# A change to a kernel

A Trainium2 kernel in raw Bass. Each change is traced through the code before it is run; then its result is given, and at the end why.

## The inputs

From the reference program:

~~~python
D_MODEL = 1024
BATCH = 1
SEQ = 256
DEPTH = 2
GRID_W = 64
CTX_LEN = 256
HEAD_DIM = 64
N_BRANCH = 4
BRANCH_W = 256
A_WIDTH = 256
NA_HEADS = 4
NA_WIN_R = 8
NA_WIN_C = 16
GQA_Q_HEADS = 4
GQA_KV_HEADS = 2
GQA_GROUP = GQA_Q_HEADS // GQA_KV_HEADS
Q_BLOCK = 128
ROPE_THETA = 10000.0
RWKV_HEADS = 4
RW = RWKV_HEADS * HEAD_DIM
LORA_W = 64
LORA_A = 64
LORA_G = 128
RW_SHIFT = 3 * RW + LORA_W + LORA_A
D_FF = 2816
NORM_EPS = 1e-6
LN_X_EPS = 64e-5
COLS_A = 3 * A_WIDTH
COLS_NA = 3 * NA_HEADS * HEAD_DIM
COLS_GQA = (GQA_Q_HEADS + 2 * GQA_KV_HEADS) * HEAD_DIM
COLS_RW = RW_SHIFT + LORA_G
D_IN = COLS_A + COLS_NA + COLS_GQA + COLS_RW
kernel_name = 'hybrid_parallel_dit_block'
_drawn_inputs = setup_inputs
def setup_inputs(seed: int = 0) -> dict:
    key = jax.random.key(seed)
    ks = iter(jax.random.split(key, 40))
    L = DEPTH
    D = D_MODEL
    def nrm(shape, scale):
        return jax.random.normal(next(ks), shape, jnp.float32) * scale
    def unif(shape, lo, hi):
        return jax.random.uniform(next(ks), shape, jnp.float32, lo, hi)
    return {
        'x': nrm((BATCH, SEQ, D), 1.0),
        'c': nrm((BATCH, D), 1.0),
        'ctx': nrm((BATCH, CTX_LEN, D), 1.0),
        'c_ctx': nrm((D,), 1.0),
        'ada_w': nrm((L, D, 6 * D), 0.5 * D ** -0.5),
        'ada_b': nrm((L, 6 * D), 0.02),
        'norm_mix_pre': 1.0 + nrm((L, D), 0.02),
        'norm_mix_post': 1.0 + nrm((L, D), 0.02),
        'norm_ffn_pre': 1.0 + nrm((L, D), 0.02),
        'norm_ffn_post': 1.0 + nrm((L, D), 0.02),
        'w_in': nrm((L, D, D_IN), D ** -0.5),
        'conv_a': nrm((L, 3, A_WIDTH), 3 ** -0.5),
        'na_bias': nrm((L, NA_HEADS, 2 * NA_WIN_R - 1, 2 * NA_WIN_C - 1), 0.1),
        'q_norm': 1.0 + nrm((L, HEAD_DIM), 0.02),
        'k_norm': 1.0 + nrm((L, HEAD_DIM), 0.02),
        'rw_mu': unif((L, 2, RW_SHIFT), 0.0, 1.0),
        'rw_w0': unif((L, 2, RW), -6.5, -1.5),
        'rw_w2': nrm((L, 2, LORA_W, RW), 0.1 * LORA_W ** -0.5),
        'rw_a0': nrm((L, 2, RW), 0.1),
        'rw_a2': nrm((L, 2, LORA_A, RW), 0.5 * LORA_A ** -0.5),
        'rw_kk': 0.85 + nrm((L, RW), 0.05),
        'rw_ka': 1.0 + nrm((L, RW), 0.05),
        'rw_rk': nrm((L, RWKV_HEADS, HEAD_DIM), 0.1),
        'rw_g2': nrm((L, LORA_G, RW), LORA_G ** -0.5),
        'rw_ln_w': 1.0 + nrm((L, RW), 0.02),
        'rw_ln_b': nrm((L, RW), 0.02),
        'w_branch': nrm((L, N_BRANCH, BRANCH_W, D), BRANCH_W ** -0.5),
        'w_gate': nrm((L, D, N_BRANCH * D), D ** -0.5),
        'b_gate': nrm((L, N_BRANCH * D), 0.02),
        'w_o': nrm((L, D, D), D ** -0.5),
        'ffn_up': nrm((L, D, 2 * D_FF), D ** -0.5),
        'ffn_conv': nrm((L, 3, 2 * D_FF), 3 ** -0.5),
        'ffn_down': nrm((L, D_FF, D), D_FF ** -0.5),
    }
def setup_inputs(seed=0):
    import zlib
    import numpy as np
    out = dict(_drawn_inputs(seed))
    spreads = {}
    factors = {'norm_mix_pre': 3.723,
     'norm_mix_post': 6.622,
     'norm_ffn_pre': 4.966,
     'norm_ffn_post': 6.781,
     'na_bias': 57.782,
     'q_norm': 33.364,
     'k_norm': 28.719,
     'rw_w2': 57.715,
     'rw_a0': 8.0,
     'rw_kk': 30.665,
     'rw_ka': 4.247,
     'rw_ln_w': 64.0,
     'rw_ln_b': 64.0,
     'b_gate': 8.0}
    for name, (base, spread) in spreads.items():
        noise = np.random.default_rng([zlib.crc32(name.encode()), seed]).standard_normal(out[name].shape)
        drawn = base * np.exp(spread * noise) if base else spread * noise
        out[name] = jnp.asarray(drawn.astype(out[name].dtype))
    for name, factor in factors.items():
        out[name] = (out[name] * factor).astype(out[name].dtype)
    return out
~~~

## The kernel

This version passes the check below. Parts that the changes do not touch are left out, as marked.

~~~python
from contextlib import ExitStack
import numpy as np
import concourse.bass as bass
from concourse import mybir
F32 = mybir.dt.float32
F32R = mybir.dt.float32r
ALU = mybir.AluOpType
ACT = mybir.ActivationFunctionType
AX = mybir.AxisListType.X
P = 128
LAYERS = 2
DM = 1024
KT = DM // P
# ... lines 14 to 38 left out
Z_ORDER = [12, 13, 14, 15] + list(range(12)) + list(range(16, 24))
# ... lines 40 to 71 left out
SLOT_N = 256
SPLIT = 3
# ... lines 74 to 117 left out
def modulation_jobs(blocks):
    jobs = []
    for n, b in enumerate(blocks):
        jobs.append(("mod",) + b)
        if n:
            jobs.append(("modt",) + blocks[n - 1])
    return jobs + [("modt",) + blocks[-1]]
CHUNK_FILL = {0: range(1, 7), 1: range(1, 6)}
PREP_STEP = {0: dict(shift=1, key=3, low0=5, low1=6, rest=8, decay=10, root=11, keys=10, pair0=12, pair1=13),
             1: dict(shift=0, key=1, low0=2, low1=3, rest=4, decay=5, root=6, keys=5, pair0=6, pair1=7)}
MOD_FIRST = [(0, n) for n in range(8)]
MOD_FIRST_ORDER = [n for q in range(4) for n in (q, 4 + q)]
MOD_BEFORE = [(0, n) for n in range(8, 24)] + [(1, n) for n in range(8)]
MOD_AFTER = [(1, n) for n in range(8, 24)]
def fill_plan():
    def chunks(l):
        return [("chunk", l, d, c) for d in range(2) for c in CHUNK_FILL[l]]
    plan = {}
# ... lines 136 to 143 stand in the diff
        for n, p in enumerate(points):
            last = n == len(points) - 1
# ... lines 146 to 151 stand in the diff
    elif n == 2:
        own = [("tok", l, d, "k", p) for p in range(2)] + [("ta", l, d, p) for p in range(2)]
    else:
        own = [("xv", l, d, n - 3), ("tok", l, d, "b", n - 3)]
    if d == 1:
        return own
    return own + {1: [("wl", l, 1, 0), ("al", l, 1, 0)], 3: [("wl", l, 1, 1), ("al", l, 1, 1)],
                  4: [("kss", l, 1, 0), ("kss", l, 1, 1)]}.get(n, [])
# ... lines 160 to 166 stand in the diff
            jobs += [("z", l, t)]
            jobs += [(k, l, i) for k, at in (("qss", 5), ("qsw", 14), ("vt", 17)) if n == at for i in range(3)]
        n = len(attention_units(l))
        for i in range(0, n + 2, 2):
            if i < n:
                jobs += [("S", l, i), ("S", l, i + 1)]
            if i >= 2:
                jobs += [("T", l, i - 2), ("T", l, i - 1)]
            if i // 2 == PREP_STEP[l]["low0"]:
                jobs += [("wl", l, 0, 0), ("al", l, 0, 0), ("kss", l, 0, 0), ("kss", l, 0, 1)]
            if i // 2 == PREP_STEP[l]["low1"]:
                jobs += [("wl", l, 0, 1), ("al", l, 0, 1)]
            jobs += [("gate", l) + t for t in gates_in_step(l, i // 2)]
            jobs += FILL.get(("att", l, i), [])
            if i >= 2:
                jobs += [("PV", l, i - 2), ("PV", l, i - 1)]
        for d in range(2):
            jobs += [(k, l, d, p) for p in range(2) for k in ("LM1", "ln")]
            jobs += [("bon", l, d, p) for p in range(2)]
            jobs += [("tok", l, d, "v", p) for p in range(2)]
            for n, z in enumerate(LEVELS):
                jobs += [(k, l, d, z, p) for k in ("sx", "tt") for p in range(2)]
                jobs += LEVEL_EXTRA(l, d, n)
                jobs += [("sy", l, d, z, p) for p in range(2)]
            jobs += [("tt", l, d, 2 * LEVELS[-1], p) for p in range(2)]
            jobs += [(k, l, d, p) for k in ("u0", "at") for p in range(2)]
            for c in range(NCH):
                extra = FILL.get(("chunk", l, d, c), [])
                if c:
                    jobs += [("cu", l, d, c)] + [j for j in extra if j[0] == "mod"]
                if c < NCH - 1:
                    jobs += [("ch", l, d, c)] + [j for j in extra if j[0] == "modt"]
            jobs += [(k, l, d, p) for k in ("y1", "y23") for p in range(2)]
        jobs += [("mean", l, p) for p in range(2)]
        for J in range(4):
            for i in GATE_ORDER:
                kinds = ("br",) if i in GATE_EARLY else ("gate", "br")
# ... lines 204 to 211 stand in the diff
        jobs += [("ss", l, 3)] + FILL.get(("end", l, 0), [])
    return {name: g for g, name in enumerate(jobs)}
JOB = job_list()
MOD_NO = {job[1:]: n for n, job in enumerate(j for j in JOB if j[0] == "mod")}
PAIRED = {"LM1", "LM2", "ln", "sx", "sy", "xv", "u0", "ta", "at", "cu", "y1", "y23"}
def bank_plan():
    place, release, needs = {}, {}, {}
    owner, count, g = [None] * NBANK, [0] * NBANK, 0
    early = list(JOB)[:JOB["z", 0, Z_ORDER[0]]]
    for name in early:
        k = NBANK - 2 + JOB[name] % 2
# ... lines 223 to 230 left out
        g += g % n
        k = g % NBANK
        place[name] = k
        needs[name] = {owner[x] for x in range(k, k + n)} - {None}
        count[k] += 1
        release[name] = (k, count[k])
        owner[k:k + n] = [release[name]] * n
        g += n
    return place, release, needs
PLACE, RELEASE, NEEDS = bank_plan()
# ... lines 241 to 247 stand in the diff
        return [(("w_in", l, job[2] // 2), job[2] % 2)]
    if k == "gate":
        return [(("gate", l, job[2] // 2, job[3]), job[2] % 2)]
    if k == "wo":
        return [(("w_o", l, job[2] // 2), job[2] % 2)]
    if k == "up":
        return [(("up", l, job[2] // 2, job[3]), job[2] % 2)]
    if k == "down":
        return [(("down", l, job[2], q), 0) for q in range(3)]
    return []
# ... lines 258 to 263 stand in the diff
            if half is not None:
                halves[(raw, half)] = len(halves)
                half_job.append(job)
    return slots, last_job, halves, half_job
SLOT, LAST_JOB, HALF, HALF_JOB = streams_of_weights()
HALVES = list(HALF)
def half_slot(m):
    return m if m < FIRST else m % SPLIT
def half_before(m):
    return m - FIRST if m < FIRST + SPLIT else m - SPLIT
def half_no(job):
    return HALF[blocks_of(job)[0]]
def build(nc, a, out):
    ctx = ExitStack()
    with ctx:
        def sb(name, shape):
            return ctx.enter_context(nc.sbuf_tensor(name, shape, F32))
        def sem(name):
            return ctx.enter_context(nc.semaphore(name))
# ... lines 283 to 285 left out
        ring = sb("ring", [P, RING, KT, SLOT_N])
        cvec = sb("cvec", [P, KT, 2])
        mod = sb("mod", [P, LAYERS, 48, 2])
# ... lines 289 to 299 left out
        mrow = sb("mrow", [P, 2, SLOT_N])
# ... lines 301 to 306 left out
        def at(name, kb, shape, dtype=F32):
            return nc.alloc_sbuf_tensor_at(name, [P] + shape, dtype, offset=base + 1024 * kb)
# ... lines 309 to 316 left out
        WB = at("WB", 112, [2, KT, SLOT_N])
# ... lines 318 to 320 left out
        AR = at("AR", 80, [2, KT, T], F32R)
        OB = at("OB", 48, [KT, T])
        SQB = at("SQB", 64, [KT, T])
        H2 = at("H2", 100, [2, KT, T], F32R)
        UA = at("UA", 16, [2, 20, T], F32R)
        UB = at("UB", 156, [2, FT - 20, T], F32R)
        CU = at("CU", 96, [2, T])
        F = at("F", 100, [KT, T])
        SQF = at("SQF", 116, [KT, T])
        whi_at = [132, 136, 140, 112, 116, 120]
        wlo_at = [144, 148, 152, 156, 160, 164]
# ... lines 332 to 337 stand in the diff
        def K(name, n=P):
            return con[:, CON[name]:CON[name] + n]
        def vc(l, name, i=0, n=1):
            o = l * NVEC + VEC[name] + i
            return vec[:, o:o + n]
        Ef = E
        def view(f, o, *dims):
            n = int(np.prod(dims))
            v = f[:, o:o + n]
            if len(dims) == 2:
                return v.rearrange("p (a b) -> p a b", a=dims[0])
# ... lines 349 to 398 left out
        vec_in = sem("vec_in")
        root_ready = sem("root_ready")
        gains_ready = sem("gains_ready")
        ln_root = sem("ln_root")
        w_used = sem("w_used")
        lora_in = sem("lora_in")
        small_in = [sem("small_in0"), sem("small_in1")]
        x_in = [sem("x_in0"), sem("x_in1")]
        g2_in = sem("g2_in")
        x_saved = sem("x_saved")
        wb_in = sem("wb_in")
# ... lines 410 to 415 stand in the diff
        c_zero = sem("c_zero")
        silu_c = sem("silu_c")
        hi_done = sem("hi_done")
        lo_done = sem("lo_done")
        h_hi = sem("h_hi")
        h_saved = [sem("h_saved0"), sem("h_saved1")]
        h_back = [sem("h_back0"), sem("h_back1")]
        gate_saved = [sem("gate_saved0"), sem("gate_saved1")]
        gate_back = [sem(f"gate_back{J}") for J in range(4)]
        gate_ready = sem("gate_ready")
        p_sum = sem("p_sum")
# ... lines 427 to 435 left out
        acc_lo = sem("acc_lo")
# ... lines 437 to 490 left out
        def done_at(name):
            return JOB[name] + 1
        def filled(eng, name):
            eng.wait_ge(mm_done, done_at(name))
# ... lines 495 to 507 left out
        def added(l, j, i):
            return 24 * l + 6 * (j // 2) + 2 * (GATE_ORDER.index(i) - 1) + j % 2 + 1
        def early_no(l, j, i):
            return 16 * l + GATE_TILES.index((j, i))
# ... lines 512 to 517 left out
        def _(sp):
            def ada_first(n):
                o = MOD_FIRST_ORDER.index(n)
                if o >= FIRST_SLOTS:
                    sp.wait_ge(mm_done, done_at(("mod", 0, MOD_FIRST_ORDER[o - FIRST_SLOTS])))
                sp.dma_start(ada[:, o % FIRST_SLOTS, :, :],
                             a["ada_w"][0, :, n * SLOT_N:(n + 1) * SLOT_N].rearrange("(k p) n -> p k n", p=P))\
                  .then_inc(ada_in[o % FIRST_SLOTS], 16)
            sp.dma_start(cvec[:, :, :], a["cs"].rearrange("(k p) s -> p k s", p=P)).then_inc(c_in, 16)
            sp.dma_start(con[:, 0:NCON_EARLY], a["const"][:, 0:NCON_EARLY]).then_inc(const_early, 16)
            for x in range(2):
                sp.dma_start(X[:, 4 * x:4 * x + 4, :],
                             a["xin"][512 * x:512 * x + 512, :].rearrange("(k p) t -> p k t", p=P)).then_inc(x_in[x], 16)
            ada_first(0)
# ... lines 532 to 540 stand in the diff
                if n == FIRST // 2:
                    sp.dma_start(con[:, NCON_EARLY:NCON], a["const"][:, NCON_EARLY:NCON]).then_inc(const_in, 16)
                if n >= RING:
                    old = names[n - RING]
                    if (old, 0) in HALF:
                        sp.wait_ge(lo_done, max(HALF[(old, x)] for x in range(2) if (old, x) in HALF) + 1)
                    else:
                        sp.wait_ge(mm_done, done_at(LAST_JOB[old]))
                dst = ring[:, n % RING, :, :]
                if k == "ada":
                    src = a["ada_w"][l, :, name[2] * SLOT_N:(name[2] + 1) * SLOT_N]
                elif k == "w_in":
                    src = a["w_in"][l, :, name[2] * SLOT_N:(name[2] + 1) * SLOT_N]
                elif k == "gate":
                    o = name[3] * DM + name[2] * SLOT_N
                    src = a["w_gate"][l, :, o:o + SLOT_N]
                elif k == "w_o":
                    src = a["w_o"][l, :, name[2] * SLOT_N:(name[2] + 1) * SLOT_N]
                elif k == "up":
                    o = name[3] * DFF + name[2] * SLOT_N
                    src = a["ffn_up"][l, :, o:o + SLOT_N]
# ... lines 562 to 565 left out
                sp.dma_start(dst, src.rearrange("(k p) n -> p k n", p=P)).then_inc(w_in_slot[n % RING], 16)
        @block.gpsimd
        def _(pool):
# ... lines 569 to 583 left out
            for l in range(LAYERS):
# ... lines 585 to 632 left out
                def to_chunk_end(d):
# ... lines 634 to 636 left out
                    for p in range(2):
                        pool.wait_ge(kap_done, 2 * it + p + 1)
                        if d == 1:
                            pool.wait_ge(mm_done, done_at(("tok", l, 0, "k", p)))
# ... lines 641 to 671 left out
                pool.wait_ge(mm_done, done_at(("PV", l, len(units) - 1)))
# ... lines 673 to 682 left out
                pool.wait_ge(mm_done, done_at(("tok", l, 1, "k", 1)))
# ... lines 684 to 689 left out
                pool.wait_ge(mm_done, done_at(("y23", l, 1, 1)))
                for x in range(2):
                    pool.wait_ge(gate_saved[x], 16 * 8 * (l + 1))
                for J in range(4):
                    if J >= 2:
                        pool.wait_ge(mm_done, done_at(("br", l, 2 * J - 3, 3)))
                    pool.dma_start(WB[:, J % 2, :, :],
                                   a["w_branch"][l, :, J * SLOT_N:(J + 1) * SLOT_N].rearrange("(k p) n -> p k n", p=P))\
                        .then_inc(wb_in, 16)
                    for jj in {0: (0,), 1: (1, 2, 3)}.get(J, ()):
                        for i in GATE_EARLY:
                            pool.dma_start(GB[:, i, 2 * jj:2 * jj + 2, c0:c1],
                                           gsave[i, SLOT_N * jj:SLOT_N * jj + SLOT_N, c0:c1].rearrange("(j p) t -> p j t", p=P))\
# ... lines 703 to 719 left out
        def _(act):
# ... lines 721 to 727 left out
            def norm_root(l, k):
                c0, c1 = cols(l) if k else (0, T)
                s = filled(act, ("ss", l, k))
                act.activation(rt[:, c0:c1], s[:, c0:c1], ACT.Ln, bias=eps[:, 0:1], scale=1.0 / DM)\
                   .then_inc(frees(("ss", l, k)), 1)
                emptied(act, ("ss", l, k))
                act.activation(rs[:, c0:c1], rt[:, c0:c1], ACT.Exp, scale=-0.5).then_inc(root_ready, 1)
            halves = [0]
            def split_until(n):
                while halves[0] < n:
# ... lines 738 to 741 left out
                    if m >= FIRST:
# ... lines 743 to 745 left out
                        else:
                            act.wait_ge(mm_done, done_at(HALF_JOB[half_before(m)]))
                    act.activation(whi[half_slot(m)][:, 0:kn, :],
                                   ring[:, SLOT[raw] % RING, 0:kn, P * half:P * half + P], ACT.Copy).then_inc(hi_done, 1)
                    halves[0] += 1
            def fill(point):
                for job in FILL.get(point, []):
                    if job[0] == "mod":
                        s = filled(act, job)
                        n = MOD_NO[job[1:]]
                        if n >= 2:
                            act.wait_ge(mm_done, done_at(("modt",) + rows[n % 2]))
                        rows[n % 2] = job[1:]
                        act.activation(mrow[:, n % 2, :], s[:, 0:SLOT_N], ACT.Copy).then_inc(frees(job), 1)
# ... lines 760 to 766 stand in the diff
                for i in range(KT + 1):
                    if i < KT:
                        act.wait_ge(h_half, 8 * no + i + 1)
                        for s in ss:
                            v = src[:, i, 256 * s:256 * s + 256]
                            ins = act.activation(v, v, ACT.Identity, bias=mod[:, l, shift + i, s:s + 1],
                                                 scale=amod[:, k, i, s:s + 1])
                        ins.then_inc(h_full, 1)
                    if i:
                        act.wait_ge(h_full, 8 * no + i)
# ... lines 777 to 787 left out
            def first_rows(i):
                act.wait_ge(first_gain, i // 2 + 1)
                act.wait_ge(h_half, i + 1)
                for x in range(2):
                    v = Z[:, i, 256 * x:256 * x + 256]
                    ins = act.activation(v, v, ACT.Identity, bias=mod[:, 0, i, x:x + 1], scale=amod[:, 0, i, x:x + 1])
# ... lines 794 to 797 left out
            fill(("start", 0, 0))
            for q in range(4):
# ... lines 800 to 802 left out
                first_high(2 * q + 1)
                if q < 3:
                    split_until(2 * q + 2)
                    fill(("start", 0, q + 1))
            for l in range(LAYERS):
                c0, c1 = cols(l)
                W = c1 - c0
                ns = len(streams(l))
                for i in range(KT if l else 0):
                    act.wait_ge(x_ready, 8 + i + 1)
                    square(YB[:, i, :], X[:, i, :])
# ... lines 814 to 819 stand in the diff
                    split_until(half_no(("z", l, t)) + 1 + (FIRST if l == 0 and n < SPLIT else SPLIT))
                    z0, z1 = cols(l, t)
                    s = bank(("z", l, t))
                    if t not in ACT_Z:
                        pass
                    elif t in (Z_NQ, Z_NQ + 1):
                        if l == 0:
                            act.activation(Z[:, t, 0:CTX], s[:, 0:CTX], ACT.Copy)
                        act.activation(grid_rows(Z[:, t, CTX:T]), grid_rows(s[:, CTX:T])[:, :, ::-1], ACT.Copy)\
                           .then_inc(frees(("z", l, t)), 1)
                    else:
# ... lines 831 to 891 left out
                def first_pass(step):
                    when = PREP_STEP[l]
                    if step == when["shift"]:
                        act.wait_ge(qk_ready, 3 * l + 3)
                        for i in range(3):
                            act.wait_ge(mm_done, done_at(("vt", l, i)))
# ... lines 898 to 921 left out
                for j in range(0, len(units) + 2, 2):
                    if j >= 2:
                        for u in (j - 2, j - 1):
                            nk = T if units[u][2] >= 2 else CTX
                            s = filled(act, ("T", l, u))
                            if u >= 4:
                                act.wait_ge(mm_done, done_at(("PV", l, u - 4)))
# ... lines 929 to 938 left out
                    for t in gates_in_step(l, j // 2):
                        name = ("gate", l) + t
                        n = early_no(l, *t)
                        split_until(min(half_no(name), half_no(("gate", l) + GATE_TILES[-1]) + 1 - SPLIT) + SPLIT)
# ... lines 943 to 949 left out
                    fill(("att", l, j))
                    first_pass(j // 2)
                act.wait_ge(h_saved[l], 32)
                act.wait_ge(mm_done, done_at(("PV", l, len(units) - 1)))
                for d in range(2):
# ... lines 955 to 972 left out
                    for n, z in enumerate(LEVELS):
                        for p in range(2):
                            transposed(z, p)
                        for job in LEVEL_EXTRA(l, d, n):
# ... lines 977 to 979 left out
                            elif job[0] == "ta":
# ... lines 981 to 985 left out
                            elif job[0] == "xv":
# ... lines 987 to 989 left out
                            elif job[0] == "al":
# ... lines 991 to 1019 left out
                    for c in range(NCH):
                        fill(("chunk", l, d, c))
# ... lines 1022 to 1032 left out
                    if d == 1:
                        act.wait_ge(kapw_done, 2 * it + 2)
                        act.wait_ge(betaw_done, 2 * it + 2)
                        split_until(half_no(("gate", l, 0, GATE_ORDER[0])) + SPLIT)
# ... lines 1037 to 1047 left out
                for J in range(4):
                    for i in GATE_ORDER:
                        for j in (2 * J, 2 * J + 1):
# ... lines 1051 to 1057 left out
                            split_until(min(half_no(("gate", l, j, i)) + 1 + SPLIT, half_no(("wo", l, 0)) + SPLIT))
                            if i == GATE_ORDER[3]:
                                emptied(act, ("br", l, j, GATE_ORDER[0]))
                            elif J:
# ... lines 1062 to 1064 left out
                        if READOUT.get((J, i)) == "var":
                            roots()
                    for j in (2 * J, 2 * J + 1):
                        act.wait_ge(gated, added(l, j, GATE_ORDER[3]))
                        act.activation(AR[:, 0, j, c0:c1], ACC[:, j, c0:c1], ACT.Copy).then_inc(acc_hi, 1)
                act.preload_act_table_set(ROOT_TABLE)
                for j in range(KT):
                    s = filled(act, ("wo", l, j))
                    if j < KT - 1:
                        split_until(min(half_no(("wo", l, j)) + 1 + SPLIT, half_no(("up", l, 0, 0)) + SPLIT))
                    square(SQB[:, j, c0:c1], s[:, c0:c1])
# ... lines 1076 to 1085 stand in the diff
                    act.activation(hidden(0, j)[:, c0:c1], CU[:, j % 2, c0:c1], ACT.Copy).then_inc(u_hi, 1)
                for j in range(FT):
                    for g in range(2):
                        s = filled(act, ("up", l, j, g))
                        split_until(min(half_no(("up", l, j, g)) + 1 + SPLIT, half_no(("down", l, 0)) + SPLIT))
                        if g == 0:
                            if j >= 2:
                                act.wait_ge(u_lo, l * FT + j - 1)
                            dst = CU[:, j % 2, c0:c1]
                        else:
                            dst = (rs, rt)[j % 2][:, c0:c1]
# ... lines 1097 to 1100 left out
                    emptied(act, ("up", l, j, 1))
# ... lines 1102 to 1112 left out
                fill(("end", l, 0))
        @block.vector
        def _(dve):
# ... lines 1116 to 1126 left out
                    dve.wait_ge(hi_done, m + 1)
                    dve.tensor_tensor(wlo[half_slot(m)][:, 0:kn, :],
                                      ring[:, SLOT[raw] % RING, 0:kn, P * half:P * half + P],
                                      whi[half_slot(m)][:, 0:kn, :].bitcast(F32), ALU.subtract).then_inc(lo_done, 1)
                    halves[0] += 1
            def fill(point):
                for job in FILL.get(point, []):
                    if job[0] == "modt":
                        _, l, n = job
                        s = filled(dve, job)
                        b = vc(l, "ada_b", 2 * n, 2).unsqueeze(2).to_broadcast([P, 2, 2])
# ... lines 1138 to 1145 stand in the diff
                    gb = vc(l, g, 0, 8).unsqueeze(2).to_broadcast([P, 8, 2])
                    if k % 2 == 0:
                        ins = dve.scalar_tensor_tensor(amod[:, k, :, :], mod[:, l, m:m + 8, :], 1.0, gb,
                                                       ALU.add, ALU.mult)
                    else:
                        ins = dve.tensor_tensor(amod[:, k, :, :], mod[:, l, m:m + 8, :], gb, ALU.mult)
                ins.then_inc(gains_ready, 1)
                called[0] += 1
                dve.wait_ge(gains_ready, called[0])
            called = [0]
            def norm_apply(l, k, src, tmp, dst):
# ... lines 1157 to 1195 left out
            for q in range(4):
                fill(("start", 0, q))
# ... lines 1198 to 1200 left out
                dve.scalar_tensor_tensor(amod[:, 0, 2 * q:2 * q + 2, :], mod[:, 0, 8 + 2 * q:10 + 2 * q, :], 1.0, gb,
# ... lines 1202 to 1206 left out
            dve.wait_ge(const_in, 16)
            for l in range(LAYERS):
                c0, c1 = cols(l)
                W = c1 - c0
                ns = len(streams(l))
                if l:
                    gains(l, (0,))
                link(dve.tensor_scalar(omu[:, :], vc(l, "mu", 0, 14), -1.0, 1.0, ALU.mult, ALU.add))
                link(dve.tensor_scalar(oka[:, :], vc(l, "ka", 0, 2), -0.5, 1.0, ALU.mult, ALU.add))
                link(dve.tensor_scalar(hka[:, :], vc(l, "ka", 0, 2), 0.5, None, ALU.mult))
                link(dve.tensor_scalar(hwa[:, :], vc(l, "w0", 0, 8), 0.5, None, ALU.mult))
# ... lines 1218 to 1223 stand in the diff
                        win = K("window", GRID_W).unsqueeze(1).to_broadcast([P, HEADS * 6, GRID_W])
                        bmf = bm[:, :, :, :].rearrange("p h r c -> p (h r) c")
                        link(dve.tensor_tensor(bmf, bmf, win, ALU.add))
                    split_until(half_no(("z", l, t)) + (FIRST if l == 0 and n < SPLIT else SPLIT))
                    if t in DVE_Z:
                        z0, z1 = cols(l, t)
                        s = filled(dve, ("z", l, t))
                        dve.tensor_copy(Z[:, t, z0:z1], s[:, z0:z1]).then_inc(frees(("z", l, t)), 1)
                    if n in (8, 10, 12):
                        i = (n - 8) // 2
                        z0, z1 = cols(l, Z_GQ + i)
# ... lines 1235 to 1347 left out
                for j in range(0, len(units) + 2, 2):
# ... lines 1349 to 1370 left out
                    for t in gates_in_step(l, j // 2):
                        name = ("gate", l) + t
                        split_until(min(half_no(name), half_no(("gate", l) + GATE_TILES[-1]) + 1 - SPLIT) + SPLIT)
                    fill(("att", l, j))
# ... lines 1375 to 1390 left out
                for d in range(2):
# ... lines 1392 to 1452 left out
                    for c in range(NCH):
# ... lines 1454 to 1479 left out
                        fill(("chunk", l, d, c))
# ... lines 1481 to 1485 left out
                    if d == 1:
                        split_until(half_no(("gate", l, 0, GATE_ORDER[0])) + SPLIT)
# ... lines 1488 to 1517 left out
                for J in range(4):
                    for i in GATE_ORDER:
                        for j in (2 * J, 2 * J + 1):
# ... lines 1521 to 1523 left out
                            else:
                                split_until(min(half_no(("gate", l, j, i)) + SPLIT, half_no(("wo", l, 0)) + SPLIT))
# ... lines 1526 to 1534 left out
                        if READOUT.get((J, i)) == "g2":
                            readout()
                    for j in (2 * J, 2 * J + 1):
                        dve.wait_ge(acc_hi, 8 * l + j + 1)
                        dve.tensor_tensor(AR[:, 1, j, c0:c1], ACC[:, j, c0:c1], AR[:, 0, j, c0:c1].bitcast(F32),
                                          ALU.subtract).then_inc(acc_lo, 1)
                def sum_square(k, SQ, j):
                    n = 2 * l + k // 2
                    dve.wait_ge(sq_ready, 8 * norm_no(l, k) + j + 1)
                    if j > 1:
                        dve.wait_ge(sq_summed, (KT - 2) * n + j - 1)
                    dve.tensor_tensor(SQ[:, 0, c0:c1], SQ[:, 0, c0:c1], SQ[:, j, c0:c1], ALU.add).then_inc(sq_summed, 1)
                for j in range(KT):
# ... lines 1548 to 1558 stand in the diff
                                      hidden(0, j)[:, c0:c1].bitcast(F32), ALU.subtract).then_inc(u_lo, 1)
                for j in range(FT):
                    for g in range(2):
                        split_until(min(half_no(("up", l, j, g)) + SPLIT, half_no(("down", l, 0)) + SPLIT))
                        dve.wait_ge(conv_half, 2 * (FT * l + j) + g + 1)
                        s = bank(("up", l, j, g))[:, c0:c1].rearrange("p (s t) -> p s t", s=ns)
                        o = (CU[:, j % 2, c0:c1] if g == 0 else (rs, rt)[j % 2][:, c0:c1])\
                            .rearrange("p (s t) -> p s t", s=ns)
                        link(dve.scalar_tensor_tensor(o[:, :, 1:256], s[:, :, 0:255], vc(l, "ffn_conv", 22 * g + j),
                                                      o[:, :, 1:256], ALU.mult, ALU.add))
                        dve.scalar_tensor_tensor(o[:, :, 0:255], s[:, :, 1:256], vc(l, "ffn_conv", 88 + 22 * g + j),
                                                 o[:, :, 0:255], ALU.mult, ALU.add).then_inc(frees(("up", l, j, g)), 1)
# ... lines 1571 to 1580 left out
                fill(("end", l, 0))
                dve.wait_ge(x_ready, 16 * l + 16)
        @block.tensor
        def _(pe):
# ... lines 1585 to 1591 left out
            def done(ins):
                count[0] += 1
                ins.then_inc(mm_done, 1)
# ... lines 1595 to 1598 left out
            def sum_squares(l, k, src):
                c0, c1 = cols(l) if k else (0, T)
                o = job(("ss", l, k))
# ... lines 1602 to 1638 left out
                    pe.matmul(o, hi[:, k, :], part(0, k)[:, c0:c1], start=(k == 0), stop=False)
                    pe.matmul(o, hi[:, k, :], part(1, k)[:, c0:c1], start=False, stop=False)
                    last = pe.matmul(o, lo[:, k, :], part(0, k)[:, c0:c1], start=False, stop=(k == KT - 1))
                    if k == KT - 1:
                        done(last)
            def fill(point, kind=None):
                for name in FILL.get(point, []):
                    if kind not in (None, name[0]):
                        continue
                    if name[0] == "mod":
                        if name[1:] in MOD_FIRST:
# ... lines 1650 to 1655 stand in the diff
                        for k in range(KT):
                            g = k % STRIPS
                            last = pe.matmul(o[STRIP * g:STRIP * g + STRIP, 0:SLOT_N], cpad[:, k, :], w[:, k, :],
                                             start=(k < STRIPS), stop=(k >= KT - STRIPS))
                    else:
                        pe.wait_ge(const_early, 16)
                        emptied(pe, ("mod",) + name[1:])
                        o = job(name)
                        row = mrow[:, MOD_NO[name[1:]] % 2, :]
                        for x in range(2):
                            last = pe.matmul(o[:, 2 * x:2 * x + 2], row[:, P * x:P * x + P], K("fold", 2),
                                             start=True, stop=True)
                    done(last)
            def first_products():
                names = [("z", 0, t) for t in Z_ORDER[:FIRST]]
# ... lines 1671 to 1673 left out
                def steps(ns, ks):
                    for n in ns:
# ... lines 1676 to 1679 left out
                        for k in ks:
# ... lines 1681 to 1688 left out
                fill(("start", 0, 0))
                fill(("start", 0, 1))
                steps(range(2), range(2))
                steps(range(2, 4), range(2))
                fill(("start", 0, 2))
                steps(range(4), range(2, 4))
                steps(range(4, 6), range(4))
                fill(("start", 0, 3))
                steps(range(FIRST), range(4, 6))
                steps(range(FIRST), range(6, KT))
            pe.wait_ge(silu_c, 1)
            for l in range(LAYERS):
                c0, c1 = cols(l)
                if l == 0:
# ... lines 1703 to 1708 stand in the diff
                    z0, z1 = cols(l, t)
                    if n >= (SPLIT if l else FIRST):
                        project(("z", l, t), lambda x, k: HR[:, x, k, z0:z1], z0, z1)
                    if n == 5:
                        pe.wait_ge(const_in, 16)
                        for i in range(3):
                            q0, q1 = cols(l, Z_GQ + i)
                            o = job(("qss", l, i))
                            pe.wait_ge(qsq_ready, 3 * l + i + 1)
                            done(pe.matmul(o[:, q0:q1], K("heads"), qsq[i][:, q0:q1], start=True, stop=True))
                    if n == 14:
# ... lines 1720 to 1750 left out
                for j in range(0, len(units) + 2, 2):
# ... lines 1752 to 1777 left out
                    fill(("att", l, j))
# ... lines 1779 to 1792 left out
                for d in range(2):
# ... lines 1794 to 1832 left out
                    for n, z in enumerate(LEVELS):
# ... lines 1834 to 1847 left out
                        for extra in LEVEL_EXTRA(l, d, n):
# ... lines 1849 to 1852 left out
                            elif extra[0] == "tok":
# ... lines 1854 to 1856 left out
                            elif extra[0] == "ta":
# ... lines 1858 to 1863 left out
                            elif extra[0] == "wl":
                                low_rank(1, p)
                            elif extra[0] == "kss":
                                key_norm(1, p)
                            elif extra[0] == "xv":
# ... lines 1869 to 1907 left out
                    for c in range(NCH):
                        b, x = c // 2, c % 2
                        if c:
# ... lines 1911 to 1919 left out
                            fill(("chunk", l, d, c), "mod")
                        if c < NCH - 1:
# ... lines 1922 to 1936 left out
                            fill(("chunk", l, d, c), "modt")
# ... lines 1938 to 1970 left out
                for J in range(4):
                    for i in GATE_ORDER:
# ... lines 1973 to 1985 left out
                        if READOUT.get((J, i)) == "var":
                            for p in range(2):
                                pe.wait_ge(ln_sq, 2 * l + p + 1)
                                o = job(("var", l, p))
                                done(pe.matmul(o[:, c0:c1], K("heads"), RO[:, p, c0:c1], start=True, stop=True))
                        elif READOUT.get((J, i)) == "g2":
                            pe.wait_ge(lg_done, l + 1)
                            pe.wait_ge(g2_in, 16 * (l + 1))
                            for p in range(2):
                                o = job(("g2", l, p))
                                done(pe.matmul(o[:, c0:c1], g2[:, 128 * p:128 * p + 128], siglg[:, c0:c1],
                                               start=True, stop=True))
                for j in range(KT):
# ... lines 1999 to 2005 stand in the diff
                    project(name, lambda x, k: H2[:, x, k, c0:c1], c0, c1)
                for j in range(KT):
                    project(("down", l, j), lambda x, k: hidden(x, k)[:, c0:c1], c0, c1, FT,
                            made=None if j else (u_lo, FT * l))
                sum_squares(l, 3, SQF)
                fill(("end", l, 0))
IN_NAMES = ["const", "vecs", "cs", "xin", "w2a2", "g2", "na_bias", "ada_w", "w_in", "w_branch", "w_gate", "w_o",
            "ffn_up", "ffn_down"]
def kernel(x, c, ctx, c_ctx, ada_w, ada_b, norm_mix_pre, norm_mix_post, norm_ffn_pre, norm_ffn_post,
           w_in, conv_a, na_bias, q_norm, k_norm, rw_mu, rw_w0, rw_w2, rw_a0, rw_a2, rw_kk, rw_ka, rw_rk,
           rw_g2, rw_ln_w, rw_ln_b, w_branch, w_gate, b_gate, w_o, ffn_up, ffn_conv, ffn_down):
# ... lines 2017 to 2031 left out
    arrays = dict(
# ... lines 2033 to 2036 left out
        g2=rw_g2, na_bias=na_bias, ada_w=ada_w, w_in=np.asarray(w_in)[:, :, order],
# ... lines 2038 to 2049 left out
~~~

## The check

Each version is built for the chip and then run in the instruction-level simulator with its race detector on. The run must end, and the outputs must be finite and agree with the reference within bounds. A version can fail by a data race, a semaphore race, a deadlock, NaN or inf, wrong values, a read of memory that it has not written, or a refusal by the build. The simulator fills memory that was never written with NaN and refuses most reads of bytes that still belong to an earlier tile.

## Change 1, to the kernel above

~~~diff
--- before.py
+++ after.py
@@ -136,8 +136,9 @@
     for q in range(4):
         pair = [(0, q), (0, 4 + q)]
         plan["start", 0, q] = [(kind,) + b for kind in ("mod", "modt") for b in pair]
-    before = [("att", 0, i) for i in range(0, 32, 2) if i % 8] + chunks(0)
-    after = [("end", 0, 0)] * 3 + [("att", 1, i) for i in range(0, 12, 4)] + chunks(1)
+    before = [("att", 0, i) for i in (4, 10, 16, 22, 28)] + chunks(0) \
+        + [("gap", 0, 1)] * 2 + [("gap", 0, 2)] * 2 + [("end", 0, 0)] * 3
+    after = [("gap", 1, 0), ("att", 1, 4)] + chunks(1) + [("gap", 1, 1)] * 2 + [("gap", 1, 2)] * 2
     for blocks, points in ((MOD_BEFORE, before), (MOD_AFTER, after)):
         jobs = modulation_jobs(blocks)
         assert len(points) == len(blocks)
@@ -146,6 +147,7 @@
             plan.setdefault(p, []).extend(jobs[max(0, 2 * n - 1):None if last else 2 * n + 1])
     return plan
 FILL = fill_plan()
+MOD_GAP = [job[1:] for l in range(2) for k in (1, 2) for job in FILL["gap", l, k] if job[0] == "mod"]
 def LEVEL_EXTRA(l, d, n):
     if n < 2:
         own = [("LM2", l, d, n)]
@@ -160,7 +162,7 @@
 def job_list():
     jobs = []
     for l in range(LAYERS):
-        jobs += [("ss", l, 0)]
+        jobs += [("ss", l, 0)] + FILL.get(("gap", l, 0), [])
         for q in range(4):
             jobs += FILL.get(("start", l, q), [])
         for n, t in enumerate(Z_ORDER):
@@ -204,8 +206,8 @@
                 jobs += [(k, l, j, i) for k in kinds for j in (2 * J, 2 * J + 1)]
                 jobs += [(READOUT[J, i], l, p) for p in range(2) if (J, i) in READOUT]
         jobs += [("wo", l, j) for j in range(8)]
-        jobs += [("ss", l, 1)]
-        jobs += [("ss", l, 2)]
+        jobs += [("ss", l, 1)] + FILL.get(("gap", l, 1), [])
+        jobs += [("ss", l, 2)] + FILL.get(("gap", l, 2), [])
         for j in range(FT):
             jobs += [("up", l, j, 0), ("up", l, j, 1)]
         jobs += [("down", l, j) for j in range(8)]
@@ -241,7 +243,7 @@
 def blocks_of(job):
     k, l = job[:2]
     if k == "mod":
-        if (l, job[2]) in MOD_FIRST:
+        if (l, job[2]) in MOD_FIRST or job[1:] in MOD_GAP:
             return []
         return [(("ada", l, job[2]), None)]
     if k == "z":
@@ -258,6 +260,9 @@
 def streams_of_weights():
     slots, last_job, halves, half_job = {}, {}, {}, []
     for job in JOB:
+        if job == ("ss", 1, 0):
+            for t in Z_ORDER[:SPLIT]:
+                slots.setdefault(("w_in", 1, t // 2), len(slots))
         for raw, half in blocks_of(job):
             slots.setdefault(raw, len(slots))
             last_job[raw] = job
@@ -332,6 +337,7 @@
         whi = [at(f"whi{n}", whi_at[n], [KT, P], F32R) for n in range(FIRST)]
         wlo = [at(f"wlo{n}", wlo_at[n], [KT, P], F32R) for n in range(FIRST)]
         ada = at("ada", 48, [FIRST_SLOTS, KT, SLOT_N])
+        gapbuf = at("gapbuf", 32, [2, KT, SLOT_N])
         w2a2 = at("w2a2", 126, [2, 256])
         def hidden(part, j):
             return UA[:, part, j, :] if j < 20 else UB[:, part, j - 20, :]
@@ -410,6 +416,7 @@
         x_back = sem("x_back")
         ada_in = [sem(f"ada_in{i}") for i in range(FIRST_SLOTS)]
         first_gain = sem("first_gain")
+        gap_in = [sem("gap_in0"), sem("gap_in1")]
         w_in_slot = [sem(f"w_slot{i}") for i in range(RING)]
         mm_done = sem("mm_done")
         bank_free = [sem(f"bank_free{i}") for i in range(NBANK)]
@@ -532,9 +539,22 @@
             ada_first(4)
             sp.dma_start(vec[:, :].rearrange("p (l n) -> p l n", l=LAYERS),
                          a["vecs"].rearrange("l p n -> p l n")).then_inc(vec_in, 16)
+            def ada_gap(g):
+                l, n = MOD_GAP[g]
+                sp.dma_start(gapbuf[:, g % 2, :, :],
+                             a["ada_w"][l, :, n * SLOT_N:(n + 1) * SLOT_N].rearrange("(k p) n -> p k n", p=P))\
+                  .then_inc(gap_in[g % 2], 16)
             names = list(SLOT)
             for n, name in enumerate(names):
                 k, l = name[:2]
+                if name == ("up", l, 0, 0):
+                    sp.wait_ge(acc_lo, 8 * l + 8)
+                    ada_gap(4 * l)
+                    ada_gap(4 * l + 1)
+                if name == ("up", l, 1, 0):
+                    for g in (4 * l + 2, 4 * l + 3):
+                        sp.wait_ge(mm_done, done_at(("mod",) + MOD_GAP[g - 2]))
+                        ada_gap(g)
                 if 0 < n <= FIRST // 2:
                     ada_first(n)
                     ada_first(4 + n)
@@ -760,7 +780,7 @@
             rows = [None, None]
             def norm_finish(l, k, src, dst):
                 no = 2 * l + k // 2
-                act.wait_ge(gains_ready, 2 * l + k // 2)
+                act.wait_ge(gains_ready, 4 * l + k)
                 shift = 0 if k == 0 else 24
                 ss = streams(l) if k else (0, 1)
                 c0, c1 = cols(l) if k else (0, T)
@@ -814,6 +834,7 @@
                 if l:
                     split_until(half_no(("z", l, Z_ORDER[0])) + SPLIT)
                     norm_root(l, 0)
+                    fill(("gap", l, 0))
                     norm_finish(l, 0, Z, HR)
                 for n, t in enumerate(Z_ORDER):
                     act.wait_ge(mm_done, done_at(("z", l, t)))
@@ -1076,10 +1097,12 @@
                     act.activation(OB[:, j, c0:c1], s[:, c0:c1], ACT.Copy).then_inc(frees(("wo", l, j)), 1)
                 split_until(half_no(("up", l, 0, 0)) + SPLIT)
                 norm_root(l, 1)
+                fill(("gap", l, 1))
                 for i in range(KT):
                     act.wait_ge(x_ready, 16 * l + i + 1)
                     square(SQB[:, i, c0:c1], X[:, i, c0:c1])
                 norm_root(l, 2)
+                fill(("gap", l, 2))
                 norm_finish(l, 2, YB, H2)
                 def product_hi(j):
                     act.wait_ge(u_ready, l * FT + j + 1)
@@ -1138,8 +1161,8 @@
                         dve.tensor_tensor(mod[:, l, 2 * n:2 * n + 2, :], s[:, 0:4].rearrange("p (a s) -> p a s", a=2),
                                           b, ALU.add).then_inc(frees(job), 1)
             def gains(l, ks):
-                for n in range(24):
-                    if 0 not in ks or n < 8:
+                for k in ks:
+                    for n in {0: range(8), 1: range(8, 12), 2: range(12, 20), 3: range(20, 24)}[k]:
                         emptied(dve, ("modt", l, n))
                 for k in ks:
                     m, g = ((8, "mix_pre"), (16, "mix_post"), (32, "ffn_pre"), (40, "ffn_post"))[k]
@@ -1218,6 +1241,7 @@
                 if l:
                     split_until(half_no(("z", l, Z_ORDER[0])) + SPLIT)
                     norm_apply(l, 0, X, Z, HR)
+                    fill(("gap", l, 0))
                 for n, t in enumerate(Z_ORDER):
                     if n == 12:
                         dve.wait_ge(small_in[l], 16 * 8)
@@ -1548,11 +1572,15 @@
                     if 1 < j:
                         sum_square(1, SQB, j - 1)
                     split_until(min(half_no(("wo", l, j)) + 1 + SPLIT, half_no(("up", l, 0, 0)) + SPLIT))
-                gains(l, (1, 2, 3))
+                gains(l, (1,))
                 dve.wait_ge(x_back, 16 * (l + 1))
                 residual(l, 1, OB)
+                fill(("gap", l, 1))
+                gains(l, (2,))
                 dve.wait_ge(x_ready, 16 * l + 8)
                 norm_apply(l, 2, X, YB, H2)
+                fill(("gap", l, 2))
+                gains(l, (3,))
                 def product_lo(j):
                     dve.wait_ge(u_hi, l * FT + j + 1)
                     dve.tensor_tensor(hidden(1, j)[:, c0:c1], CU[:, j % 2, c0:c1],
@@ -1650,6 +1678,10 @@
                             n = MOD_FIRST_ORDER.index(name[2])
                             pe.wait_ge(ada_in[n % FIRST_SLOTS], 16 * (n // FIRST_SLOTS + 1))
                             w = ada[:, n % FIRST_SLOTS, :, :]
+                        elif name[1:] in MOD_GAP:
+                            n = MOD_GAP.index(name[1:])
+                            pe.wait_ge(gap_in[n % 2], 16 * (n // 2 + 1))
+                            w = gapbuf[:, n % 2, :, :]
                         else:
                             w = weights(("ada",) + name[1:])
                         o = job(name)
@@ -1703,6 +1735,7 @@
                     first_products()
                 else:
                     sum_squares(l, 0, YB)
+                    fill(("gap", l, 0))
                     project_first([("z", l, t) for t in Z_ORDER[:SPLIT]], lambda x, k: HR[:, x, k, :],
                                   [cols(l, t) for t in Z_ORDER[:SPLIT]], (h_ready, 16 * l))
                 for n, t in enumerate(Z_ORDER):
@@ -1999,7 +2032,9 @@
                     project(("wo", l, j), lambda x, k: AR[:, x, k, c0:c1], c0, c1,
                             made=None if j else (acc_lo, 8 * l))
                 sum_squares(l, 1, SQB)
+                fill(("gap", l, 1))
                 sum_squares(l, 2, SQB)
+                fill(("gap", l, 2))
                 ups = [("up", l, j, g) for j in range(FT) for g in range(2)]
                 project_first(ups[:SPLIT], lambda x, k: H2[:, x, k, :], [(c0, c1)] * SPLIT, (h_ready, 16 * l + 8))
                 for name in ups[SPLIT:]:
~~~

### Trace

1. Hunks in order.
 - `fill_plan`: new points, including ("gap", l, k).
 - `MOD_GAP`: the blocks in gaps k=1,2 of each layer.
 - `job_list`: gap jobs follow ("ss",l,0), ("ss",l,1), ("ss",l,2).
 - `blocks_of`: gap blocks leave the ring.
 - `streams_of_weights`: the first layer-1 `w_in` slots are placed at ("ss",1,0).
 - `gapbuf`: arena 32 KiB, [2,8,256] fp32, 16 KiB per partition.
 - `gap_in`: two semaphores.
 - SP: `ada_gap`, a wait on `acc_lo` at ("up",l,0,0), waits on `mm_done` at ("up",l,1,0).
 - ScalarE: `gains_ready` becomes `4 * l + k`; three gap fills.
 - VectorE: `gains` is split by k; three gap fills.
 - TensorE: a `gapbuf` operand; three gap fills.

2. Do the point counts fit the assert? `MOD_BEFORE` has 24 blocks; points are 5 + 12 chunks + 2 + 2 + 3 = 24. `MOD_AFTER` has 16; points are 1 + 1 + 10 + 2 + 2 = 16. Slice n gives mod n and modt n-1, the last also its own modt. So att gets (0,8)..(0,12), chunks get (0,13)..(0,23) and (1,0), gap (0,1) gets (1,1),(1,2), gap (0,2) gets (1,3),(1,4), end gets (1,5)..(1,7). Layer 1: gap (1,0) gets (1,8), att 4 gets (1,9), chunks get (1,10)..(1,19), gap (1,1) gets 20, 21, gap (1,2) gets 22, 23. `MOD_GAP` is thus exactly four entries per layer, matching the index `4 * l`.

3. Does TensorE still run in JOB order, on which `mm_done` rests? TensorE calls `fill(("gap", l, 1))` right after `sum_squares(l, 1, SQB)`, likewise for 2, and gap 0 after `sum_squares(l, 0, YB)`. The job list has the same places. ("gap",0,0) does not exist, so the early bank list is unchanged. The counts agree.

4. Are modulation rows ready for each `gains`? Layer 0, k=1,2,3 need blocks 8..23; the last, modt (0,23), is in chunk (0,1,6), before the gaps. Layer 1, k=0 needs 0..7; modt (1,7) is in ("end",0,0), which VectorE runs before layer 1. k=1 needs 8..11, done in chunks. k=2 needs 12..19; modt (1,19) is in gap (1,1), and `fill(("gap", l, 1))` precedes `gains(l, (2,))`. k=3 needs 20..23; modt 21, 22 and 23 come in gap (1,2), before `gains(l, (3,))`. `norm_finish` with k=2 also reads the shift rows 24..31, blocks 12..15, which the k=2 list includes. `emptied(dve, ...)` closes each.

5. Does `4 * l + k` match the increments? `ins.then_inc(gains_ready, 1)` stands after the k loop, one per call. Calls: layer 0 k=1,2,3 give 1,2,3; layer 1 k=0,1,2,3 give 4,5,6,7. Waits: (0,2) is 2, (1,0) is 4, (1,2) is 6. Each equals the right call. `called` counts calls too, so VectorE's own wait is right.

6. `gap_in` values: g=0,2,4,6 increment `gap_in[0]` to 16, 32, 48, 64; TensorE waits `16 * (n // 2 + 1)`, the same. Odd g likewise. Could two DMAs share one semaphore in flight? g=2 is issued after `mm_done` of the mod of g=0, and g=4 after `acc_lo` reaches 16, long after the mod of g=2. The Trainium skill says that only the full 16 means that all the data landed, and that two in-flight DMAs on one semaphore mislead; here one is in flight per semaphore. The same waits order the overwrite of each half after TensorE's read.

7. Can SP's new waits form a cycle? At ("up",l,0,0) it needs `acc_lo` 8(l+1). The gate loop's splits stop at `half_no(("wo", l, 0)) + SPLIT`, so they need only gate and w_o blocks, streamed earlier. At ("up",l,1,0) it needs the gap-1 mods. Before them ScalarE runs `split_until(half_no(("up", l, 0, 0)) + SPLIT)`: halves of jobs up (0,0), (0,1), (1,0), which are raws ("up",l,0,0) and ("up",l,0,1), both already streamed. No cycle.

8. Layer 1's start: does the ring ada (1,8) block the first splits? ScalarE splits z 12, 13, 14 (raws 6 and 7) before it serves the gap. Without the placement at ("ss",1,0) the ada would precede them in the stream. `slots.setdefault(("w_in", 1, t // 2), len(slots))` puts 6 and 7 first, then the ada. Slots they replace are end adas or older, finished by then. RING's value is left out, but no wait here points forward.

9. Gap cycles between engines. Gap 1: TensorE mod, modt, mod, modt; ScalarE's gap fill follows `norm_root(l, 1)` and precedes the squares that ss 2 needs, so `emptied(pe, ("mod",) ...)` is met. `mrow` reuse waits for the modt two mods back, which TensorE issues before the mod concerned. Gap 2 follows `norm_root(l, 2)` and precedes `norm_finish`; VectorE serves the gap-1 modts before `norm_apply` and the gap-2 modts after it. Would TensorE need a gap-2 modt bank before that? Only ups reach it by rotation, and `norm_apply` does not wait on ups. Within a rotation as long as the gap itself, earlier owners are ss, mod or gap-1 modt, all freed earlier. No cycle appears.

10. `gapbuf` bytes: 2 x 8 x 256 x 4 = 16384, so 32..48 KiB. Printed neighbours: `OB` 48..64, `SQB` 64..80, `AR` 80..112, `CU` 96..100, `H2` 100..132, `WB` 112..128. Only `UA`, 16..96, overlaps: `hidden(0, 8)` to `hidden(0, 15)` lie at 32..48. ScalarE writes them after `u_ready`, which follows up products. The Trainium skill states that matmuls complete in program order, so the gap mods have finished reading. Going backwards, layer 1's load follows `acc_lo` 16, later than layer 0's down products.

11. What else held 32..48 before `acc_lo`? The placements of `Z`, `YB`, `ACC`, `GB` and `HR` are left out. At `acc_lo` 8(l+1) the last ACC reads by ScalarE (through `acc_hi`) and VectorE are done, and the gate and branch products of that layer before them. A tensor written after that, `YB` in `norm_apply(l, 2, X, YB, H2)`, is the open point: nothing printed puts it at 32.

12. Operands: `gapbuf` is F32 SBUF with shape [P,8,256], as `ada`, used as moving operand of 256 columns into half a bank. `cpad`, `mrow` and `fold` already outlived layer 0's FFN, since the earlier plan used them in ("end",0,0). ScalarE's added instruction is Copy; the Trainium skill says copy is in every table set.

13. Att points for layer 0 become 4, 10, 16, 22, 28, all even and with fewer ring adas than before. Job order there is gates then FILL, with the ScalarE and VectorE loops printed in that order.

14. Weighing: counts, semaphore values, row dependencies and issue orders close. The riskiest access is the SP load into `gapbuf` over reused arena bytes, closed by `sp.wait_ge(acc_lo, 8 * l + 8)` and, for the second pair, the `mm_done` wait. A residual chance of a data race remains from the unprinted placements. The forecast is a pass.

Verdict before the run: it passes the check (chance of passing: 76 in 100).

### Result

The version passed the check. It also gave the right result on a Trainium2 chip.

## Why change 1 passed

A near version deadlocked:

~~~text
DeadlockException: Deadlock detected!
simulate(): machine quiescent with 61 timeline(s) still parked — deadlock:
  core 0 I-17775: parked on SemWait { wait: SyncWait { sync_type: semaphore, id: 166, ant_name: Some("sq_ready"), wait_mode: sem_ge_imm, wait_value: Some(49), wait_reg: None }, receive_overhead_ns: 29 }
  core 0 I-3426: parked on SemWait { wait: SyncWait { sync_type: semaphore, id: 172, ant_name: Some("x_ready"), wait_mode: sem_ge_imm, wait_value: Some(17), wait_reg: None }, receive_overhead_ns: 8 }
[cut]
~~~

From that version to this one:

~~~diff
--- before.py
+++ after.py
@@ -781,5 +781,5 @@
             def norm_finish(l, k, src, dst):
                 no = 2 * l + k // 2
-                act.wait_ge(gains_ready, 3 * l + k // 2)
+                act.wait_ge(gains_ready, 4 * l + k)
                 shift = 0 if k == 0 else 24
                 ss = streams(l) if k else (0, 1)
@@ -1573,8 +1573,9 @@
                         sum_square(1, SQB, j - 1)
                     split_until(min(half_no(("wo", l, j)) + 1 + SPLIT, half_no(("up", l, 0, 0)) + SPLIT))
-                gains(l, (1, 2))
+                gains(l, (1,))
                 dve.wait_ge(x_back, 16 * (l + 1))
                 residual(l, 1, OB)
                 fill(("gap", l, 1))
+                gains(l, (2,))
                 dve.wait_ge(x_ready, 16 * l + 8)
                 norm_apply(l, 2, X, YB, H2)
~~~

The weak point is VectorE's order in layer 1. `fill_plan` puts modt (1,19) in ("gap", 1, 1), and `gains` for k=2 waits for modt 12 to 19. The bank of modt (1,19) is freed only by VectorE's own `fill(("gap", l, 1))`. `gains(l, (2,))` stands after that fill, and `residual(l, 1, OB)`, whose body is not printed, ran before that fill without needing it, since the run ended.

The near version called `gains(l, (1, 2))` before both. In layer 0 all the blocks it needs were emptied in the attention and chunk fills. In layer 1 VectorE would wait for modt (1,19), which it drains only later, so the residual never runs.

The message fits. `x_ready` at 17 is `16 * l + i + 1` with l=1, i=0: ScalarE, past its gap fill, waiting for the first residual row before it squares X. `sq_ready` at 49 is 8·6+1, likely TensorE in `sum_squares(l, 2, SQB)`, fed by those squares. VectorE's own wait, likely a `bank_free`, is in the cut part. The rule comes from the code: an in-order engine may not wait for a count that only its own later instruction raises.

The trace in hindsight. The forecast was right. Step 4 decided it: it places modt (1,19) in gap (1,1) and notes that `fill(("gap", l, 1))` precedes `gains(l, (2,))`, the order whose absence deadlocked the near version. Step 4 has one slip, without effect: it puts all of blocks (1,8) to (1,11) in the chunks, but modt (1,8) is in ("att", 1, 4), still before `gains(l, (1,))`. Recounted: 24 and 16 points, `gains_ready` calls 1 to 7 with waits 2, 4 and 6, `gap_in` 16 to 64, and `gapbuf` 16384 bytes at 32 to 48 KiB. Step 8 rested on an unprinted RING, step 9's bank rotation on an unprinted NBANK, and step 11 on unprinted placements. The simulator pass settles those for its run: no race on the arena bytes and no cycle; the chip's right result is a separate run.

To carry over. When work that an engine drains is moved later in its own program, check each wait of that engine on the drained result: it must stand after the drain in every layer, since an earlier layer may have met it by other means.
